# A change to a kernel

A Trainium2 kernel in Tile. Each change is traced through the code before it is run; then its result is given, and at the end why.

## The inputs

From the reference program:

~~~python
D_MODEL = 2048
BATCH = 1
SEQ = 256
DEPTH = 2
CHUNK = 64
N_LEFT_CHUNKS = 8
BAND = (N_LEFT_CHUNKS + 1) * CHUNK
HEAD_DIM = 64
N_HEADS = D_MODEL // HEAD_DIM
D_FF = 4 * D_MODEL
N_A_LAYERS = DEPTH // 2
N_B_LAYERS = DEPTH - N_A_LAYERS
DECAY_LORA = 96
ICLR_LORA = 96
GATE_LORA = 256
REL_CLIP = 256
RMS_EPS = 1e-6
GN_EPS = 64e-5
kernel_name = "rwkv7_yoco_chunk_band_attn_adaln"
_drawn_inputs = setup_inputs
def setup_inputs(seed: int = 0) -> dict:
    key = jax.random.key(seed)
    ks = iter(jax.random.split(key, 64))
    D = D_MODEL
    nrm = lambda shape, s: jax.random.normal(next(ks), shape, jnp.float32) * s
    nA, nB, L = N_A_LAYERS, N_B_LAYERS, DEPTH
    return {
        "x": nrm((BATCH, SEQ, D), 1.0),
        "c": nrm((BATCH, D), 1.0),
        "w_ada": nrm((L, D, 6 * D), 0.5 * D ** -0.5),
        "b_ada": nrm((L, 6 * D), 0.01),
        "g_mix": 1.0 + nrm((L, D), 0.02),
        "g_mlp": 1.0 + nrm((L, D), 0.02),
        "w_up": nrm((L, D, D_FF), D ** -0.5),
        "w_down": nrm((L, D_FF, D), D_FF ** -0.5),
        "rwkv_mu": jax.random.uniform(next(ks), (nA, 6, D), jnp.float32),
        "rwkv_w_r": nrm((nA, D, D), D ** -0.5),
        "rwkv_w_k": nrm((nA, D, D), D ** -0.5),
        "rwkv_w_v": nrm((nA, D, D), D ** -0.5),
        "rwkv_w_o": nrm((nA, D, D), D ** -0.5),
        "rwkv_w0": -1.0 + nrm((nA, D), 0.5),
        "rwkv_w1": nrm((nA, D, DECAY_LORA), D ** -0.5),
        "rwkv_w2": nrm((nA, DECAY_LORA, D), 0.5 * DECAY_LORA ** -0.5),
        "rwkv_a0": nrm((nA, D), 0.5),
        "rwkv_a1": nrm((nA, D, ICLR_LORA), D ** -0.5),
        "rwkv_a2": nrm((nA, ICLR_LORA, D), 0.5 * ICLR_LORA ** -0.5),
        "rwkv_g1": nrm((nA, D, GATE_LORA), D ** -0.5),
        "rwkv_g2": nrm((nA, GATE_LORA, D), GATE_LORA ** -0.5),
        "rwkv_k_k": 0.85 + nrm((nA, D), 0.05),
        "rwkv_k_a": 1.0 + nrm((nA, D), 0.05),
        "rwkv_r_k": nrm((nA, N_HEADS, HEAD_DIM), 0.1),
        "rwkv_ln_w": 1.0 + nrm((nA, D), 0.02),
        "rwkv_ln_b": nrm((nA, D), 0.01),
        "attn_w_q": nrm((nB, D, D), D ** -0.5),
        "attn_w_o": nrm((nB, D, D), D ** -0.5),
        "attn_rel_bias": nrm((nB, N_HEADS, 2 * REL_CLIP + 1), 0.5),
        "w_ada_kv": nrm((D, 2 * D), 0.5 * D ** -0.5),
        "b_ada_kv": nrm((2 * D,), 0.01),
        "g_kv": 1.0 + nrm((D,), 0.02),
        "w_k_shared": nrm((D, D), D ** -0.5),
        "w_v_shared": nrm((D, D), D ** -0.5),
        "g_final": 1.0 + nrm((D,), 0.02),
    }
def setup_inputs(seed=0):
    import zlib
    import numpy as np
    out = dict(_drawn_inputs(seed))
    spreads = {}
    factors = {'g_mix': 5.607,
     'g_mlp': 8.757,
     'rwkv_k_k': 152.824,
     'rwkv_ln_w': 180.298,
     'rwkv_ln_b': 200.0,
     'b_ada_kv': 8.0,
     'g_kv': 53.864,
     'g_final': 24.487,
     'attn_rel_bias': 17.066}
    for name, (base, spread) in spreads.items():
        noise = np.random.default_rng([zlib.crc32(name.encode()), seed]).standard_normal(out[name].shape)
        drawn = base * np.exp(spread * noise) if base else spread * noise
        out[name] = __import__('jax').numpy.asarray(drawn.astype(out[name].dtype))
    for name, factor in factors.items():
        out[name] = (out[name] * factor).astype(out[name].dtype)
    return out
~~~

## The kernel

This version passes the check below. Parts that the changes do not touch are left out, as marked.

~~~python
import math
from contextlib import ExitStack, nullcontext
from itertools import cycle
import numpy as np
import concourse.bacc as _bacc
import concourse.bass as bass
import concourse.tile as tile
from concourse import mybir
from concourse.bass_utils import run_bass_kernel_spmd
F32 = mybir.dt.float32
F32R = mybir.dt.float32r
AF = mybir.ActivationFunctionType
ALU = mybir.AluOpType
AX = mybir.AxisListType
P = 128
D = 2048
T = 256
KT = D // P
DFF = 8192
NQ = 2
FT = DFF // NQ // P
NPAIR = D // P
C = 64
H = C // 2
RMS_EPS = 1e-6
GN_EPS = 64e-5
SCALED = 12
TE = T + 2
HK = 8
VECS = ["g_mix0", "g_mix1", "g_mlp0", "g_mlp1", "g_kv", "g_final",
        "mu0", "mu1", "mu2", "mu3", "mu4", "mu5",
        "w0", "a0", "k_k", "k_a", "r_k", "ln_w", "ln_b"]
VI = {n: i for i, n in enumerate(VECS)}
def _constants():
    i = np.arange(C)
    parts, at = [], {}
    def put(name, a):
        a = np.asarray(a, np.float32)
        if a.shape[0] == C:
            a = np.concatenate([a, a], 0)
        at[name] = (sum(p.shape[1] for p in parts), a.shape[1])
        parts.append(a)
    put("cols", np.tile(np.array([RMS_EPS, GN_EPS, -0.5, 1.0, 1 / 32], np.float32), (P, 1)))
# ... lines 44 to 48 left out
    for l in range(5):
# ... lines 50 to 52 left out
        put(f"lev{l}", np.tile(-m.T[:H, :H].astype(np.float32), (2, 1)))
    put("eye", np.eye(C))
    put("eye_h", np.tile(np.eye(H), (2, 1)))
# ... lines 56 to 59 left out
    put("reset", np.tile((np.arange(T) % C != 0).astype(np.float32), (P, 1)))
    return np.concatenate(parts, 1), at
CST, CST_AT = _constants()
QS = [slice(H * i, H * i + H) for i in range(4)]
C_RMS, C_GN, C_MHALF, C_ONE, C_32ND = range(5)
class Pair:
    EARLY, INV, LATE = 8, 10, 10
    def __init__(self, body, j, v, tw, ta, tg, e01):
        self.b, self.j, self.v, self.tw, self.ta, self.tg, self.e01 = body, j, v, tw, ta, tg, e01
        A, B = slice(0, C), slice(C, P)
        self.heads = ((0, A, B), (1, B, A))
    def s(self, name="s", bufs=10):
        return self.b.pw.tile([P, T], F32, tag=name, bufs=bufs, name=name)
    def big(self, name, bufs):
        return self.b.pw.tile([P, 4, P], F32, tag=name, bufs=bufs, name=name)
    @staticmethod
    def ch(t):
        return t.rearrange("p (c t) -> p c t", t=C)
    def both(self, o, rhs):
        for c in range(4):
            for half in range(2):
                for i, K, S in self.heads:
                    n = i ^ half
                    self.b.mm(o[i][C * n:C * n + C, c, :], self.bkh[K, c, i ^ n, :], rhs[K, c, :],
                                     start=True, stop=True, tile_position=(C * i, C * n))
    def tiles(self, o, lhsT, rhs, pairs):
        for c in range(4):
            for R, K in pairs:
                self.b.mm(o[QS[K], c, :], lhsT[QS[R], c, :], rhs[QS[R], c, :], start=True, stop=True,
                                        tile_position=(H * R, H * K))
    def parts(self, func, src, scale=1.0, eng=None):
        nc, pw = self.b.nc, self.b.pw
        H, L = (pw.tile([P, T], F32R, tag=n, bufs=2, name=n) for n in ("sH", "sL"))
        nc.scalar.activation(H, src, func, scale=scale)
        if func != AF.Copy:
            t = self.s("pt", 2)
            nc.scalar.activation(t, src, func, scale=scale)
            src = t
        (eng or nc.gpsimd).tensor_tensor(out=L, in0=src, in1=H, op=ALU.subtract)
        return H, L
    def head_sums(self, ps, parts):
        for i, t in enumerate(parts):
            self.b.mm(ps, self.b.bones, t, start=(i == 0), stop=(i == 1))
    def early(self):
        b, nc, j, k, r, v, s, ch = self.b, self.b.nc, self.j, self.k, self.r, self.v, self.s, self.ch
        pw, vec, cst, e01 = b.pw, b.vec, b.cst, self.e01
        lw = pw.tile([96, 2, P], F32, tag="lw", bufs=1, name="lw")
        nc.sync.dma_start(out=lw, in_=b.d["lora2"][j, :96, 0:2])
        z = b.psm()
        b.mm(z[:, 0:T], lw[:, 0, :], self.tw, start=True, stop=True)
        b.mm(z[:, T:2 * T], lw[:, 1, :], self.ta, start=True, stop=True)
        sw, a = s(), s()
        for o, at, b0 in ((sw, 0, "w0"), (a, T, "a0")):
# ... lines 113 to 115 left out
        yield
# ... lines 117 to 122 left out
        pss = b.psm()[:, :T]
        self.head_sums(pss, sq)
        cum = s()
        nc.vector.tensor_tensor_scan(out=cum, data0=cst("reset"), data1=sw, initial=0.0, op0=ALU.mult, op1=ALU.add)
        e0, e1 = e01[:, :, 0:C], e01[:, :, 1:C + 1]
        nc.scalar.activation(e1, ch(cum), AF.Exp, scale=-1.0)
        e2 = s()
        nc.scalar.activation(e2, cum, AF.Exp)
        self.pc = pw.tile([P, 4, 1], F32, tag="pc", bufs=5, name="pc")
        nc.gpsimd.tensor_copy(self.pc, e01[:, :, C:C + 1])
        yield
# ... lines 134 to 141 left out
        nc.gpsimd.tensor_tensor(out=bh, in0=a, in1=e2, op=ALU.mult)
        yield
        nc.vector.scalar_tensor_tensor(out=rr, in0=rr, scalar=-0.5, in1=ss, op0=ALU.mult, op1=ALU.mult)
        nc.vector.scalar_tensor_tensor(out=rs, in0=rr, scalar=1.5, in1=rs, op0=ALU.add, op1=ALU.mult)
        kk = s()
        nc.vector.scalar_tensor_tensor(out=kk, in0=k, scalar=vec("k_k", j), in1=rs, op0=ALU.mult, op1=ALU.mult)
        nc.vector.scalar_tensor_tensor(out=km, in0=km, scalar=1.0, in1=k, op0=ALU.add, op1=ALU.mult)
        yield
        kr = self.kr = self.big("kr", 5)
        nc.vector.tensor_tensor(out=kr[:, :, 0:C], in0=ch(kk), in1=e0, op=ALU.mult)
        bkh = self.bkh = pw.tile([P, 4, 2, C], F32, tag="bkh", bufs=3, name="bkh")
        nc.vector.tensor_tensor(out=bkh[:, :, 1, :], in0=ch(bh), in1=ch(kk), op=ALU.mult)
        nc.vector.tensor_tensor(out=kr[:, :, C:P], in0=ch(r), in1=e1, op=ALU.mult)
        yield
        rkp = self.rkp = pw.tile([P, T], F32, tag="rkp", bufs=3, name="rkp")
# ... lines 157 to 160 left out
        for c in range(4):
            for q in range(4):
                i = 1 - q // 2
                K, h = self.heads[i][1], H * (q % 2)
                b.mm(pd[QS[q], c, :], bkh[K, c, 1, h:h + H], kr[K, c, h:h + C], start=True, stop=True,
                                 tile_position=(C * i, H * q))
        near = pw.tile([P, 4, C], F32, tag="da", bufs=2, name="da")
        nc.scalar.copy(near, pd)
        da, u = near[:, :, 0:H], self.half("u", 5)
        self.da, self.u, self.low = da, u, near[:, :, H:C]
# ... lines 171 to 174 left out
    def half(self, name, bufs):
        return self.b.pw.tile([P, 4, H], F32, tag=name, bufs=bufs, name=name)
    def every(self, name):
        return self.b.cst(name).unsqueeze(1).to_broadcast([P, 4, H])
    def turned(self, src):
        t = self.half("tt", 2)
        self.b.nc.vector.transpose(out=t.rearrange("p c t -> p (c t)"), in_=src.rearrange("p c t -> p (c t)"))
        return t
    def wide(self):
        return self.b.pp.tile([P, 4, P], F32, tag="gr", bufs=1, name="gr")
    def block(self):
        return next(self.b.blocks)
    def chain(self):
        return next(self.b.chains)
    def pair_of_banks(self):
        return [t.rearrange("p c k -> p (c k)").rearrange("p (e k) -> p e k", k=C)
                for t in (self.wide(), self.b.psm().rearrange("p (c k) -> p c k", c=4))]
    def invert(self):
# ... lines 193 to 197 left out
        for l in range(1, 6):
            xs = half("xs", 2)
            pi = self.block()
            if l < 5:
                al = half("al", 3)
                nc.gpsimd.tensor_tensor(out=al, in0=da, in1=every(f"lev{l}"), op=ALU.mult)
                self.tiles(pi, al, tt_, [(i, i) for i in range(4)])
                nc.vector.tensor_tensor(out=xs, in0=pi, in1=every("eye_h"), op=ALU.add)
            else:
                for c in range(4):
                    for R, K in down:
                        b.mm(pi[QS[K], c, :], self.low[QS[R], c, :], tt_[QS[R], c, :], start=True,
                                         stop=True, tile_position=(H * R, H * K))
                for i, K in enumerate(QS):
                    if i % 2:
# ... lines 213 to 216 left out
            if l < 5:
                self.tiles(pi, xs, u, [(i, i) for i in range(4)])
                tt_ = turned(pi)
                u = half("u", 5)
                nc.scalar.copy(u, pi)
            else:
                self.tiles(pi, u, xs, up)
                for K in QS[1::2]:
                    nc.scalar.copy(uf[K, :, 0:H], pi[K])
            yield
    def late(self):
        b, nc, j, s, ch, v, cst = self.b, self.b.nc, self.j, self.s, self.ch, self.v, self.b.cst
        kr, u, pc, heads = self.kr, self.u, self.pc, self.heads
        pw, pp = b.pw, b.pp
        X = pw.tile([P, 2, 4, 3, C], F32, tag="X", bufs=2, name="X")
# ... lines 232 to 234 left out
        for i in range(2):
            nc.vector.tensor_tensor(out=X[:, i, :, 0:2, :].rearrange("p c a t -> p c (a t)"), in0=pg[i], in1=ui,
                                    op=ALU.mult)
        G = pw.tile([P, 2, 4, C], F32, tag="G", bufs=2, name="G")
        pt = self.chain()
        for c in range(4):
            for i, K, S in heads:
                b.mm(pt[K, c, :], ch(v)[K, c, :], cst("cen")[K], start=True, stop=True)
        for i, K, S in heads:
            nc.scalar.copy(G[K, i], pt[K])
        dg = pw.tile([P, 4, C], F32, tag="dg", bufs=1, name="dg")
        nc.gpsimd.tensor_tensor(out=dg, in0=cst("eye").unsqueeze(1).to_broadcast([P, 4, C]),
                                in1=pc.to_broadcast([P, 4, C]), op=ALU.mult)
        bn = self.parts(AF.Copy, self.rkp)
        yield
        pa = self.chain()
        for c in range(4):
            for i, K, S in heads:
                b.mm(pa[S, c, :], X[K, i, c, 0, :], G[K, i, c, :], start=True, stop=True)
        for i, K, S in heads:
            nc.scalar.copy(G[S, i], pa[S])
        pt = self.pair_of_banks()
        self.both(pt, dg)
        for c in (1, 2):
            for i, K, S in heads:
                b.mm(pt[i][S, 3 + c, :], kr[K, c, 0:C], cst("eye")[K], start=True, stop=True)
        kT = pw.tile([P, 2, C], F32, tag="kT", bufs=1, name="kT")
        for i, K, S in heads:
            nc.scalar.copy(X[:, i, :, 2, :], pt[i][:, 0:4, :])
            nc.scalar.copy(kT[S], pt[i][S, 4:6, :])
        pbn = pp.tile([P, 2, T], F32, tag="py", bufs=1, name="py")[:, 1, :]
        self.head_sums(pbn, bn)
        nc.vector.tensor_tensor(out=v, in0=pbn, in1=v, op=ALU.mult)
        yield
        pr = self.pair_of_banks()
        for n in range(4):
            for m in range(2):
                for i, K, S in heads:
                    O = S if m == 0 else K
                    b.mm(pr[m][O, n, :], u[S, n, :], X[S, i, n, 1 + m, :], start=True, stop=True,
                                     tile_position=(S.start, O.start))
# ... lines 276 to 279 left out
        Z = pw.tile([P, 3, C], F32, tag="Z", bufs=1, name="Z")
        M = pw.tile([P, 2, C], F32, tag="M", bufs=1, name="M")
        def state(c, ps):
            if c:
                for i, K, S in heads:
                    b.mm(ps[K, 0, :], M[K, c - 1, :], Z[K, c - 1, :], start=True, stop=False)
            for i, K, S in heads:
                b.mm(ps[K, 0, :], X[:, i, c, 2, :], G[:, i, c, :], start=c == 0, stop=True)
            nc.scalar.copy(Z[:, c, :], ps[:, 0, :])
        ps = self.chain()
        for c in (1, 2):
            for i, K, S in heads:
                b.mm(ps[K, c, :], kT[S, c - 1, :], X[S, i, c, 2, :], start=True, stop=True)
        state(0, ps)
        nc.vector.tensor_tensor(out=M, in0=ps[:, 1:3, :], in1=dg[:, 1:3, :], op=ALU.add)
        yield
        state(1, self.chain())
        yield
        state(2, self.chain())
        yield
        pa = self.chain()
        for c in (1, 2, 3):
            for i, K, S in heads:
                b.mm(pa[S, c, :], X[K, i, c, 0, :], G[K, i, c, :], start=c == 1, stop=False)
        for c in (1, 2, 3):
            for i, K, S in heads:
                b.mm(pa[S, c, :], kr[K, c, 0:C], Z[K, c - 1, :], start=False, stop=c == 3)
        for i, K, S in heads:
            nc.scalar.copy(G[S, i, 1:4], pa[S, 1:4])
        yield
        lg = pw.tile([P, 2, P], F32, tag="lg", bufs=1, name="lg")
        nc.sync.dma_start(out=lg, in_=b.d["lora2"][j, :, 2:4])
        pyt = pp.tile([P, 2, T], F32, tag="py", bufs=1, name="py")
        py = pyt[:, 0, :]
# ... lines 314 to 316 left out
        for c in range(4):
            for i, K, S in heads:
                b.mm(ch(py)[K, c, :], G[:, i, c, :], X[:, i, c, 1, :], start=False, stop=c == 3)
        sq = self.parts(AF.Square, py, eng=nc.vector)
        yield
        var, pg = pyt[:, 1, :], pyt[:, 1, :]
        self.head_sums(var, sq)
        rg = s("sl", 3)
# ... lines 325 to 330 left out
        nc.vector.scalar_tensor_tensor(out=rg, in0=v, scalar=b.vec("ln_b", j), in1=rg, op0=ALU.add, op1=ALU.add)
        nc.vector.tensor_tensor(out=v, in0=pg, in1=rg, op=ALU.mult)
        yield
class Body:
    RAW_BUFS = 3
    MLP_RING = 6
    ATT_RING = 3
    W_BUFS = 3
    SLOTS = 5
    _INV = (("invert", 1), ("invert", 0))
    ORDER = ((*_INV, ("late", 1), ("late", 0), ("early", 0)),) * 3 + ((*_INV, ("early", 0), ("late", 0), ("late", 1)),) * 2
    DRAIN_STEPS = (10, 7, 7, 8, 8)
    ADA_SLOTS = (0, 1, 2, 3, 4)
    ADA_DRAIN = ((0, 1, 2, 3, 4),) * 3 + ((0, 1, 2, 3, 4, 4),) * 2
    def __init__(self, ctx, tc, d):
        self.tc, self.nc, self.d, self.ctx = tc, tc.nc, d, ctx
    def cst(self, name, rows=slice(None)):
        o, n = CST_AT[name]
        return self.csts[rows, o:o + n]
    def col(self, i, rows=slice(None)):
        o, _ = CST_AT["cols"]
        return self.csts[rows, o + i:o + i + 1]
    def vec(self, name, kt=None):
        i = VI[name]
        return self.vecs[:, i, :] if kt is None else self.vecs[:, i, kt:kt + 1]
    def raw(self, src, shape=None, ring=None):
        pool, tag, bufs = ring or self.raw_ring()
        t = pool.tile([P, HK * P], F32, tag=tag, bufs=bufs, name=tag)
        if shape is not None:
            t = t.rearrange("p (a b) -> p a b", a=shape)
        self.nc.sync.dma_start(out=t, in_=src)
        return t
    def raw_ring(self):
        self.nraw += 1
        if self.wx is not None and self.nraw % 2:
            return self.wx, "rawx", self.RAW_BUFS
        return self.wp, "raw", self.RAW_BUFS
    def halves(self, raw, lo=0):
        nc = self.nc
        H = self.wp.tile([P, HK, P], F32R, tag="wH", bufs=self.W_BUFS, name="wH")
        L = self.wp.tile([P, HK, P], F32R, tag="wL", bufs=self.W_BUFS, name="wL")
        Hf, Lf = (t.rearrange("p a b -> p (a b)")[:, lo:] for t in (H, L))
        raw = raw[:, lo:]
        nc.scalar.copy(Hf, raw)
        self.nhalf += 1
        eng = nc.gpsimd if self.pool_every and self.nhalf % self.pool_every == 0 else nc.vector
        eng.tensor_tensor(out=Lf, in0=raw, in1=Hf, op=ALU.subtract)
        return H, L
    def weight_part(self, src, lo, hi):
        half, at = lo // HK * HK * P, lo % HK * P
        pool, tag, bufs = self.raw_ring()
        t = pool.tile([P, HK * P], F32, tag=tag, bufs=bufs, name=tag)
        n = at if hi == KT else 0
        self.nc.sync.dma_start(out=t[:, n:], in_=src[:, half + n:half + HK * P])
        return [self.halves(t, n)] * (KT // HK)
    def weight(self, src):
        return [self.halves(self.raw(src[:, i * HK * P:(i + 1) * HK * P])) for i in range(KT // HK)]
    def proj(self, ps, w, a, kts=(0, KT), first=True, last=True):
        nc = self.nc
        for kt in range(*kts):
            H, L = w[kt // HK]
            i = kt % HK
            nc.tensor.matmul(ps, H[:, i, :], a(kt)[:, 0, :], start=(first and kt == 0), stop=False)
            nc.tensor.matmul(ps, H[:, i, :], a(kt)[:, 1, :], start=False, stop=False)
            ins = nc.tensor.matmul(ps, L[:, i, :], a(kt)[:, 0, :], start=False, stop=(last and kt == KT - 1))
        return ins.ins
    def proj2(self, ps, w, a, kts=(0, KT), first=True, last=True):
        nc = self.nc
        for kt in range(*kts):
            H, L = w[kt // HK]
            i = kt % HK
            nc.tensor.matmul(ps, H[:, i, :], a(kt), start=(first and kt == 0), stop=False)
            ins = nc.tensor.matmul(ps[:, 0, :], L[:, i, :], a(kt)[:, 0, :], start=False,
                                   stop=(last and kt == KT - 1))
        return ins.ins
    def new_hl(self):
        return self.hp.tile([P, KT, 2, TE], F32R, tag="aHL", bufs=2, name="aHL")
    def ada_src(self, layer, part):
        if layer == "kv":
            at, w = 2 * 96 + 16 * part, self.d["w_ada_kv"]
        else:
            at, w = 96 * layer + 16 * part, self.d["w_ada"][layer]
        return w[:, part * D:(part + 1) * D], self.bada[:, at:at + KT]
    def ada_work(self, layer, part):
# ... lines 415 to 418 left out
        for half in range(KT // HK):
            self.fin(HK)
            acc = self.wp.tile([P, n_], F32, tag="acc", bufs=1, name="acc")
# ... lines 422 to 433 left out
    def ada_sum(self, acc, dst, half, bias):
        nc = self.nc
        ps = self.psm()[:, :HK]
        for n in range(HK):
            for g in range(0, P, 32):
                self.mm(ps[g:g + 32, n:n + 1], acc[:, n * P + g:n * P + g + 32], self.col(C_ONE),
                                 start=True, stop=True, tile_position=(0, g))
            if n == HK - 1:
                o = slice(half * HK, (half + 1) * HK)
                nc.vector.tensor_tensor(out=dst[:, o], in0=ps, in1=bias[:, o], op=ALU.add)
            yield
    def fin(self, n):
        for _ in range(n):
            next(self.fins, None)
    def ada_all(self):
        for layer, part in [(0, 2), (0, 4), (0, 3), (0, 5), ("kv", 1), ("kv", 0),
                            (1, 1), (1, 0), (1, 2), (1, 4), (1, 3), (1, 5)]:
            yield from self.ada_work(layer, part)
            self.ada_done.add((layer, part))
    def mark(self):
        dve = self.nc.vector.engine
        self.after = next(i for i in reversed(self.nc.cur_bb.bb.instructions) if i.engine == dve)
    def ada(self, n=1):
        with self.tc.issue_after(self.after) if self.after is not None else nullcontext():
            for _ in range(n):
                next(self.adas, None)
    def mm(self, *args, **kw):
        with self.tc.issue_after(self.last_pe()) if self.pinned else nullcontext():
            self.nc.tensor.matmul(*args, **kw)
    def last_pe(self):
        pe = self.nc.tensor.engine
        return next(i for i in reversed(self.nc.cur_bb.bb.instructions) if i.engine == pe)
    def ada_need(self, *keys):
        while not all(k in self.ada_done for k in keys):
            next(self.adas, None)
        self.fin(HK)
    def gain(self, g, key):
        t = self.gains[g] = self.gp.tile([P, KT], F32, name=f"gain_{g}")
        self.nc.vector.scalar_tensor_tensor(out=t, in0=self.mods[key], scalar=1.0, in1=self.vec(g),
                                            op0=ALU.add, op1=ALU.mult)
        return t
    def ss_reset(self):
        self.ss = self.np.tile([P, T], F32, tag="ss", bufs=1, name="ss")
    def ss_add(self, x, n, eng=None):
        nc = self.nc
        if n == 0:
            nc.scalar.activation(self.ss, x, AF.Square)
        else:
            sq = self.scr[:, n % 2, :]
            nc.scalar.activation(sq, x, AF.Square)
            if eng == "apart":
                self.apart = sq
                return
            (eng or nc.gpsimd).tensor_tensor(out=self.ss, in0=self.ss, in1=sq, op=ALU.add)
    def rstd(self, ps=None):
# ... lines 489 to 497 left out
        y = self.np.tile([P, T], F32, tag="rstd", bufs=1, name="rstd")
# ... lines 499 to 504 left out
    def scaled(self, hl, n, x, gain):
        nc = self.nc
        H, L = hl[:, n, 0, 0:T], hl[:, n, 1, 0:T]
        g = gain[:, n:n + 1]
        nc.scalar.activation(H, x, AF.Copy, scale=g)
        nc.vector.scalar_tensor_tensor(out=L, in0=x, scalar=g, in1=H, op0=ALU.mult, op1=ALU.subtract)
    def normed(self, hl, g, rstd, gain, sh):
        nc = self.nc
        ns = range(4 * g, 4 * g + 4)
        t = self.scr
        nc.vector.tensor_tensor(out=t, in0=self.x[:, 4 * g:4 * g + 4, :],
                                in1=rstd.unsqueeze(1).to_broadcast([P, 4, T]), op=ALU.mult)
        for i, n in enumerate(ns):
            for o in (hl[:, n, 0, 0:T], t[:, i, :]):
                nc.scalar.activation(o, t[:, i, :], AF.Identity, scale=gain[:, n:n + 1], bias=sh[:, n:n + 1])
        nc.vector.tensor_tensor(out=hl[:, 4 * g:4 * g + 4, 1, 0:T], in0=t, in1=hl[:, 4 * g:4 * g + 4, 0, 0:T],
                                op=ALU.subtract)
    def shift_col(self, hl, sh):
        nc = self.nc
        H, L = hl[:, :, 0, :], hl[:, :, 1, :]
        s = sh.unsqueeze(2).to_broadcast([P, KT, TE - T])
        nc.scalar.copy(H[:, :, T:TE], s)
        nc.vector.tensor_tensor(out=L[:, :, T:TE], in0=s, in1=H[:, :, T:TE], op=ALU.subtract)
    def split(self, hl, n, src, eng=None):
        nc = self.nc
        H, L = hl[:, n, 0, 0:T], hl[:, n, 1, 0:T]
        nc.scalar.copy(H, src)
        (eng or nc.vector).tensor_tensor(out=L, in0=src, in1=H, op=ALU.subtract)
    def run(self):
        nc, tc, d = self.nc, self.tc, self.d
        ctx = self.ctx
        gp = self.gp = ctx.enter_context(tc.tile_pool(name="gp", bufs=1))
        self.wp = ctx.enter_context(tc.tile_pool(name="wp", bufs=2))
        nc.scalar.preload_act_table_set("natural_log_exp_and_others")
        self.hp = ctx.enter_context(tc.tile_pool(name="hp", bufs=2))
        self.csts = gp.tile([P, CST.shape[1]], F32, name="csts")
        self.vecs = gp.tile([P, len(VECS), KT], F32, name="vecs")
        self.bada = gp.tile([P, 2 * 96 + 32], F32, name="bada")
        self.ct = gp.tile([P, KT], F32, name="ct")
        nc.scalar.dma_start(out=self.ct, in_=d["c"])
        self.mods, self.gains = {}, {}
        for layer in (0, 1, "kv"):
            for part in range(2 if layer == "kv" else 6):
                self.mods[(layer, part)] = gp.tile([P, KT], F32, name=f"mod_{layer}_{part}")
        self.nhalf, self.pool_every = 0, 0
        self.nraw, self.wx, self.pinned = 0, None, False
        self.after = self.apart = None
# ... lines 552 to 556 left out
        with ExitStack() as st:
            self.np = st.enter_context(tc.tile_pool(name="npl", bufs=1, side="right", reuse_waits="tile"))
            xp = st.enter_context(tc.tile_pool(name="xp", bufs=1, side="right", reuse_waits="tile"))
            self.wx = st.enter_context(tc.tile_pool(name="wx1", bufs=1, side="right", reuse_waits="tile"))
            self.scr = self.np.tile([P, 4, T], F32, name="scr")
            self.x = xp.tile([P, KT, T], F32, name="x")
# ... lines 563 to 568 left out
            with ExitStack() as s2:
                pp = s2.enter_context(tc.tile_pool(name="ps_m0", bufs=2, space=bass.MemoryType.PSUM, reuse_waits="tile"))
                self.psm = lambda: pp.tile([P, 512], F32, tag="m", bufs=2, name="m")
                hkv = self.mlp(s2, pp, 0, hl, (0, 3), "g_kv", ("kv", 1), ("kv", 0))
            with ExitStack() as s2:
                pp = s2.enter_context(tc.tile_pool(name="ps_at", bufs=2, space=bass.MemoryType.PSUM, reuse_waits="tile"))
                self.psm = lambda: pp.tile([P, 512], F32, tag="m", bufs=1, name="m")
# ... lines 576 to 578 left out
            with ExitStack() as s2:
                pp = s2.enter_context(tc.tile_pool(name="ps_m1", bufs=2, space=bass.MemoryType.PSUM, reuse_waits="tile"))
                self.psm = lambda: pp.tile([P, 512], F32, tag="m", bufs=2, name="m")
# ... lines 582 to 587 left out
    def layer_a(self, st, sp):
        nc, tc, d = self.nc, self.tc, self.d
        pa = st.enter_context(tc.tile_pool(name="pa", bufs=1))
        v = pa.tile([P, KT, T], F32, name="v")
        tw = pa.tile([96, T], F32, name="tw")
        ta = pa.tile([96, T], F32, name="ta")
        tg = pa.tile([P, 2, T], F32, name="tg")
        with ExitStack() as s1:
            pp = s1.enter_context(tc.tile_pool(name="ps_a", bufs=2, space=bass.MemoryType.PSUM))
            self.psm = lambda: pp.tile([P, 512], F32, tag="m", bufs=1, name="m")
            s2 = s1.enter_context(ExitStack())
            ph = s2.enter_context(tc.tile_pool(name="ph", bufs=1))
            self.wx = s2.enter_context(tc.tile_pool(name="wx0", bufs=1))
            s3 = s2.enter_context(ExitStack())
            pb = self.np = s3.enter_context(tc.tile_pool(name="pb", bufs=1))
            self.scr = pb.tile([P, 4, T], F32, name="scr")
            h = ph.tile([P, KT, T + 1], F32, name="h")
# ... lines 605 to 610 left out
            crep = pb.tile([P, KT, 32], F32, name="crep")
            nc.vector.tensor_copy(crep, self.ct.unsqueeze(2).to_broadcast([P, KT, 32]))
            nc.vector.memset(h[:, :, 0:1], 0.0)
            gain = self.gp.tile([P, KT], F32, name="gain_g_mix0")
            def ada_load(m):
                raws = {}
                for part in (1, 0):
                    for a in range(KT // HK):
                        raw = raws[part, a] = pb.tile([P, HK, P], F32, tag="rawa", bufs=6, name="rawa")
                        nc.sync.dma_start(out=raw, in_=d["w_ada0"][m, part, a])
                return raws
            def ada_products(m):
                raws = ada_load(m) if m else raws0
                ps = self.psm().rearrange("p (i n) -> p i n", i=4)
                for part in (1, 0):
                    for kt in range(KT):
                        g = 32 * (kt % 4)
                        nc.tensor.matmul(ps[g:g + 32, part, :], crep[:, kt, :], raws[part, kt // HK][:, kt % HK, :],
                                         start=(part == 1 and kt < 4), stop=(part == 0 and kt >= KT - 4),
                                         tile_position=(0, g))
                t = pb.tile([P, 2, P], F32, tag="adat", bufs=1, name="adat")
                nc.scalar.copy(t, ps[:, 0:2, :])
                return ps[:, 2, :], t
# ... lines 634 to 647 left out
            pss = pp.tile([P, 2, T], F32, tag="t", bufs=1, name="t")[:, 0, :]
# ... lines 649 to 657 left out
            def diff(n):
                xx = ph.tile([P, T], F32, tag="xx", bufs=2, name="xx")
                (nc.gpsimd if n > 1 else nc.vector).tensor_tensor(out=xx, in0=h[:, n, 0:T], in1=h[:, n, 1:T + 1],
                                                                  op=ALU.subtract)
                return xx
            def behind():
                return tc.issue_after(self.last_pe())
            def mixed(m, n, xx):
                t = ph.tile([P, T], F32, tag="mix", bufs=4, name="mix")
                nc.vector.scalar_tensor_tensor(out=t, in0=xx, scalar=self.vec(f"mu{m}", n),
                                               in1=h[:, n, 1:T + 1], op0=ALU.mult, op1=ALU.add)
                return t
            xv, xk = self.new_hl(), self.new_hl()
            pv = [pp.tile([P, 2, T], F32, tag=f"v{i}", bufs=1, name=f"v{i}") for i in range(4)]
            pl = [pp.tile([P, 2, T], F32, tag=f"l{i}", bufs=1, name=f"l{i}") for i in range(2)]
            def v_part_weight(n):
                return self.halves(self.raw(d["w_v"][n // 4, n % 4])) if n < KT else None
            def v_part(g, i, tag="t"):
                H, L = self.v_next
                ps = pp.tile([P, 2, T], F32, tag=tag, bufs=1, name="t")
# ... lines 678 to 690 left out
            for n in range(KT):
                lw = pb.tile([P, 448], F32, tag="lw1", bufs=3, name="lw1")
# ... lines 693 to 706 left out
                H, L = self.halves(raw)
# ... lines 708 to 751 left out
        with ExitStack() as s1:
            pw = self.pw = s1.enter_context(tc.tile_pool(name="pw", bufs=1, reuse_waits="tile"))
            pp = self.pp = sp.enter_context(tc.tile_pool(name="ps_b", bufs=1, space=bass.MemoryType.PSUM,
                                                         reuse_waits="tile"))
            si = ExitStack()
            pi = si.enter_context(tc.tile_pool(name="ps_i", bufs=1, space=bass.MemoryType.PSUM, reuse_waits="tile"))
            iv = pi.tile([P, 4, 4, C // 2], F32, name="iv")
            chn = pp.tile([P, 2, 4, C], F32, name="chn")
            self.blocks = cycle(iv[:, i] for i in range(4))
            self.chains = cycle(chn[:, i] for i in range(2))
            self.psm = lambda: pp.tile([P, 512], F32, tag="ms", bufs=2, name="ms")
            e01 = [pw.tile([P, 4, C + 1], F32, name=f"e01_{i}") for i in range(2)]
            self.bones = pw.tile([P, P], F32R, name="bones")
            self.uf = [pw.tile([P, 4, C], F32, name=f"uf_{i}") for i in range(2)]
# ... lines 766 to 770 left out
            def proj_steps(pr):
                for dst, hl in (("k", xk), ("r", xr)):
# ... lines 773 to 776 left out
                    ps = pp.tile([P, 2, T], F32, tag="pj", bufs=2, name="pj")
                    for kt in range(KT):
# ... lines 779 to 783 left out
                        if kt == KT - 1:
                            t = pw.tile([P, T], F32, tag=dst, bufs=2, name=dst)
# ... lines 786 to 789 left out
            def out_steps():
# ... lines 791 to 793 left out
                for n, lo, hi in todo + [(n, 0, HK) for n in range(4, 8)]:
                    if n % 2 == 0 and lo == 0:
                        if n == 4:
                            si.close()
                            ps = sp.enter_context(tc.tile_pool(name="ps_o", bufs=1, space=bass.MemoryType.PSUM,
                                                               reuse_waits="tile")).tile([P, 2 * T], F32, name="o")
                        else:
                            tag = "gr" if n > 4 else "pj"
                            ps = pp.tile([P, 2 * T], F32, tag=tag, bufs=1 + (tag == "pj"), name="o")
# ... lines 803 to 816 left out
            for p in range(NPAIR + span - 1):
# ... lines 818 to 833 left out
                for slot in range(self.SLOTS):
                    order = sorted(live, key=lambda g: self.ORDER[slot].index(g[3]))
                    for gens in (order, [dense]):
                        with nullcontext() if gens is order else tc.issue_after(self.last_pe()):
                            for g in gens:
                                while g[2] * self.SLOTS < g[1] * (slot + 1):
                                    next(g[0], None)
                                    g[2] += 1
                        if gens is order:
                            self.mark()
                            if slot == 3:
                                self.fin(HK)
# ... lines 846 to 852 left out
    def out_proj(self, pp, wname, hl, gate, g, sc, sh, begun=()):
# ... lines 854 to 858 left out
        for n0 in range(0, KT, 2):
            sums = []
            self.mark()
            for n in (n0, n0 + 1):
# ... lines 863 to 869 left out
                else:
                    ps = pp.tile([P, 2, T], F32, tag="pj", bufs=2, name="pj")
# ... lines 872 to 885 left out
    def mlp(self, st, pp, layer, hl, up_sh, g, sc, sh):
        nc, tc, d = self.nc, self.tc, self.d
        hp = st.enter_context(tc.tile_pool(name=f"hid{layer}", bufs=1, reuse_waits="tile"))
# ... lines 889 to 891 left out
        for q in range(NQ):
            hid = []
            for f in range(FT):
# ... lines 895 to 897 left out
                ps = pp.tile([P, 2, T], F32, tag="pj", bufs=3, name="pj")
                t = hp.tile([P, T], F32, tag="t", bufs=2, name="t")
# ... lines 900 to 912 left out
                if f < FT - KT:
                    h = hp.tile([P, 2, T], F32R, tag="hHL", bufs=FT - KT + 1, name="hHL")
# ... lines 915 to 934 left out
            for n in range(KT):
                self.mark()
                ps = pp.tile([P, 2, T], F32, tag="pj", bufs=3, name="pj")
# ... lines 938 to 960 left out
    def ada_tick(self, i, n, of):
        self.ada((i + 1) * n // of - i * n // of)
    def attention(self, st, pp, hkv):
        nc, tc, d = self.nc, self.tc, self.d
        pk = st.enter_context(tc.tile_pool(name="pat", bufs=1, reuse_waits="tile"))
        self.ada_ring = (pk, "rawt", self.ATT_RING)
        ks = pk.tile([P, KT, T], F32, name="ks")
        vt = pk.tile([P, KT, 2, P], F32, name="vt")
        full = self.new_hl()
        def project(wsrc, hl, dst, ada, between=()):
            between = iter(between)
            self.mark()
            w = self.weight(wsrc)
            ps = pp.tile([P, 2, T], F32, tag="pj", bufs=2, name="pj")
            for kt in range(0, KT, 4):
                ins = self.proj2(ps, w, lambda kt: hl[:, kt, :, 0:T], (kt, kt + 4))
                with tc.issue_after(ins):
                    next(between, lambda: None)()
            nc.scalar.copy(dst, ps[:, 0, :])
            nc.vector.tensor_tensor(out=dst, in0=ps[:, 1, :], in1=dst, op=ALU.add)
            self.ada(ada)
        self.ada_need((1, 1), (1, 0))
        gain = self.gain("g_mix1", (1, 1))
        for j in range(KT):
            if j < SCALED:
                self.mark()
                w = self.weight(d["w_k_shared"][j])
                ps = pp.tile([P, 2, T], F32, tag="pj", bufs=2, name="pj").rearrange("p i t -> p (i t)")
# ... lines 989 to 991 left out
                b = pk.tile([P, 1], F32, tag="b", bufs=2, name="b")
# ... lines 993 to 1005 left out
        def token_major(j, t):
            pt = self.psm().rearrange("p (a b) -> p a b", b=P)
            for tt in range(2):
                nc.tensor.transpose(pt[:, tt, :], t[:, tt * P:(tt + 1) * P], self.cst("ident"))
            nc.scalar.copy(vt[:, j, :, :], pt[:, 0:2, :])
        none = lambda: None
        turn = none
        for j in range(KT):
            t = pk.tile([P, T], F32, tag="q", bufs=3, name="vf")
# ... lines 1015 to 1020 left out
        def scores(j, q):
            out = []
            for hd in range(2):
                K = slice(C * hd, C * hd + C)
                bias = pk.tile([P, 384], F32, tag="bias", bufs=3, name="bias")
# ... lines 1026 to 1028 left out
                S = pp.tile([P, 512], F32, tag="S", bufs=2, name="S")
                nc.tensor.matmul(S[:, 0:P], q[K, 0:P], ks[K, j, 0:P], start=True, stop=True)
                nc.tensor.matmul(S[:, P:384], q[K, P:T], ks[K, j, :], start=True, stop=True)
                s = pk.tile([P, 384], F32, tag="s", bufs=4, name="s")
                nc.vector.scalar_tensor_tensor(out=s, in0=S[:, 0:384], scalar=C ** -0.5, in1=bias,
                                               op0=ALU.mult, op1=ALU.add)
                m = pk.tile([P, 4], F32, tag="mx", bufs=4, name="mx")
# ... lines 1036 to 1044 left out
        def weighted(j, probs):
            po = pp.tile([P, T], F32, tag="po", bufs=1, name="po")
            sTs = []
            for s in probs:
                pT = pp.tile([P, 512], F32, tag="pT", bufs=2, name="pT")
                for i in range(3):
                    nc.tensor.transpose(pT[:, i * P:(i + 1) * P], s[:, i * P:(i + 1) * P], self.cst("ident"))
                sT = pk.tile([P, 384], F32, tag="sT", bufs=2, name="sT")
# ... lines 1053 to 1055 left out
            for hd, sT in enumerate(sTs):
                K = slice(C * hd, C * hd + C)
# ... lines 1058 to 1062 left out
        for j in range(KT + 2):
            before = last
            last = weighted(j - 2, probs.pop(j - 2)) if j >= 2 else iter(())
            def score():
                if 0 < j <= KT:
                    probs[j - 1] = scores(j - 1, qs.pop(j - 1))
            rest, step = (lambda: next(before, None)), (lambda: next(last, None))
            if j < KT:
                qs[j] = pk.tile([P, T], F32, tag="q", bufs=3, name="q")
# ... lines 1072 to 1077 left out
def _cols(a):
    return np.ascontiguousarray(np.asarray(a).reshape(-1, KT, P).transpose(2, 0, 1))
def _pack(w):
    w = np.asarray(w)
    kb, nb = w.shape[0] // D, w.shape[1] // P
    w = w.reshape(kb, KT, P, nb, P).transpose(0, 3, 2, 1, 4)
    return np.ascontiguousarray(w).reshape(kb * nb, P, D)
# ... lines 1085 to 1126 left out
def build(arrays):
    nc = _bacc.Bacc("TRN2", target_bir_lowering=False, num_devices=1)
    d = {n: nc.dram_tensor(n, a.shape, F32, kind="ExternalInput").ap() for n, a in arrays.items()}
    d["out"] = nc.dram_tensor("out", (P, KT, T), F32, kind="ExternalOutput").ap()
    with tile.TileContext(nc) as tc, ExitStack() as ctx:
        Body(ctx, tc, d).run()
    if not nc.is_finalized():
        nc.finalize()
    return nc
def kernel(**inputs):
    arrays = _arrange(**inputs)
    nc = build(arrays)
    r = run_bass_kernel_spmd(nc, [arrays], core_ids=[0])
    out = np.asarray(r.results[0]["out"])
    return out.transpose(1, 0, 2).reshape(D, T).T[None].copy()
~~~

## The check

Each version is built for the chip and then run in the instruction-level simulator with its race detector on. The run must end, and the outputs must be finite and agree with the reference within bounds. A version can fail by a data race, a semaphore race, a deadlock, NaN or inf, wrong values, a read of memory that it has not written, or a refusal by the build. The simulator fills memory that was never written with NaN and refuses most reads of bytes that still belong to an earlier tile. Tile gives a tile its slot at its first write; tiles of one tag take their slots in the order in which the code first writes them, while other ready work may be reordered; a deadlock over slots is found when the kernel is built. The race detector takes semaphore waits and drains, with what follows from them, as order. Queue order serves between TensorE's matmuls and transposes, except in the row-tile case below; on another engine it does not order a compute instruction's write after an earlier compute instruction's read, whatever the distance. It also counts as data races, when nothing orders them, two engines on one PSUM bank and 32-partition quadrant, reads included; two matmuls from different row tiles of one tiling mode into one bank and quadrant; and two Pool instructions in which different Q7 cores both read or both write the same 16 partitions, the cores being counted from each operand's start partition. A wait on an engine's compute instruction covers its earlier compute instructions. Most reads of SBUF or PSUM bytes last written under another tensor's name are refused, padding included.

## Change 1, to the kernel above

~~~diff
--- before.py
+++ after.py
@@ -81,7 +81,7 @@
                 for i, K, S in self.heads:
                     n = i ^ half
                     self.b.mm(o[i][C * n:C * n + C, c, :], self.bkh[K, c, i ^ n, :], rhs[K, c, :],
-                                     start=True, stop=True, tile_position=(C * i, C * n))
+                              start=True, stop=True, tile_position=(C * i, C * n))
     def tiles(self, o, lhsT, rhs, pairs):
         for c in range(4):
             for R, K in pairs:
@@ -108,12 +108,14 @@
         z = b.psm()
         b.mm(z[:, 0:T], lw[:, 0, :], self.tw, start=True, stop=True)
         b.mm(z[:, T:2 * T], lw[:, 1, :], self.ta, start=True, stop=True)
+        yield
         sw, a = s(), s()
         for o, at, b0 in ((sw, 0, "w0"), (a, T, "a0")):
             nc.vector.tensor_scalar(out=o, in0=z[:, at:at + T], scalar1=vec(b0, j), scalar2=-80.0,
                                     op0=ALU.add, op1=ALU.max)
             nc.scalar.activation(o, o, AF.Exp, scale=-1.0)
         yield
+        yield
         sq = self.parts(AF.Square, k, vec("k_k", j))
         for o in (sw, a):
             nc.scalar.activation(o, o, AF.Ln, bias=b.col(C_ONE))
@@ -122,6 +124,7 @@
         yield
         pss = b.psm()[:, :T]
         self.head_sums(pss, sq)
+        yield
         cum = s()
         nc.vector.tensor_tensor_scan(out=cum, data0=cst("reset"), data1=sw, initial=0.0, op0=ALU.mult, op1=ALU.add)
         e0, e1 = e01[:, :, 0:C], e01[:, :, 1:C + 1]
@@ -130,6 +133,7 @@
         nc.scalar.activation(e2, cum, AF.Exp)
         self.pc = pw.tile([P, 4, 1], F32, tag="pc", bufs=5, name="pc")
         nc.gpsimd.tensor_copy(self.pc, e01[:, :, C:C + 1])
+        yield
         yield
         rs, ss, rr = s(), s(), s()
         nc.vector.tensor_scalar(out=ss, in0=pss, scalar1=1e-24, scalar2=None, op0=ALU.max)
@@ -141,17 +145,20 @@
         bh = s()
         nc.gpsimd.tensor_tensor(out=bh, in0=a, in1=e2, op=ALU.mult)
         yield
+        yield
         nc.vector.scalar_tensor_tensor(out=rr, in0=rr, scalar=-0.5, in1=ss, op0=ALU.mult, op1=ALU.mult)
         nc.vector.scalar_tensor_tensor(out=rs, in0=rr, scalar=1.5, in1=rs, op0=ALU.add, op1=ALU.mult)
         kk = s()
         nc.vector.scalar_tensor_tensor(out=kk, in0=k, scalar=vec("k_k", j), in1=rs, op0=ALU.mult, op1=ALU.mult)
         nc.vector.scalar_tensor_tensor(out=km, in0=km, scalar=1.0, in1=k, op0=ALU.add, op1=ALU.mult)
         yield
+        yield
         kr = self.kr = self.big("kr", 5)
         nc.vector.tensor_tensor(out=kr[:, :, 0:C], in0=ch(kk), in1=e0, op=ALU.mult)
         bkh = self.bkh = pw.tile([P, 4, 2, C], F32, tag="bkh", bufs=3, name="bkh")
         nc.vector.tensor_tensor(out=bkh[:, :, 1, :], in0=ch(bh), in1=ch(kk), op=ALU.mult)
         nc.vector.tensor_tensor(out=kr[:, :, C:P], in0=ch(r), in1=e1, op=ALU.mult)
+        yield
         yield
         rkp = self.rkp = pw.tile([P, T], F32, tag="rkp", bufs=3, name="rkp")
         nc.vector.scalar_tensor_tensor(out=rkp, in0=r, scalar=vec("r_k", j), in1=km, op0=ALU.mult, op1=ALU.mult)
@@ -164,6 +171,7 @@
                 K, h = self.heads[i][1], H * (q % 2)
                 b.mm(pd[QS[q], c, :], bkh[K, c, 1, h:h + H], kr[K, c, h:h + C], start=True, stop=True,
                                  tile_position=(C * i, H * q))
+        yield
         near = pw.tile([P, 4, C], F32, tag="da", bufs=2, name="da")
         nc.scalar.copy(near, pd)
         da, u = near[:, :, 0:H], self.half("u", 5)
@@ -202,12 +210,14 @@
                 al = half("al", 3)
                 nc.gpsimd.tensor_tensor(out=al, in0=da, in1=every(f"lev{l}"), op=ALU.mult)
                 self.tiles(pi, al, tt_, [(i, i) for i in range(4)])
+                yield
                 nc.vector.tensor_tensor(out=xs, in0=pi, in1=every("eye_h"), op=ALU.add)
             else:
                 for c in range(4):
                     for R, K in down:
                         b.mm(pi[QS[K], c, :], self.low[QS[R], c, :], tt_[QS[R], c, :], start=True,
                                          stop=True, tile_position=(H * R, H * K))
+                yield
                 for i, K in enumerate(QS):
                     if i % 2:
                         nc.scalar.mul(xs[K], pi[K], -1.0)
@@ -216,11 +226,13 @@
             pi = self.block()
             if l < 5:
                 self.tiles(pi, xs, u, [(i, i) for i in range(4)])
+                yield
                 tt_ = turned(pi)
                 u = half("u", 5)
                 nc.scalar.copy(u, pi)
             else:
                 self.tiles(pi, u, xs, up)
+                yield
                 for K in QS[1::2]:
                     nc.scalar.copy(uf[K, :, 0:H], pi[K])
             yield
@@ -232,14 +244,15 @@
         ui = cst("ui").unsqueeze(1).to_broadcast([P, 4, P])
         pg = [self.wide(), b.psm().rearrange("p (c k) -> p c k", c=4)]
         self.both(pg, kr)
+        pt = self.chain()
+        for c in range(4):
+            for i, K, S in heads:
+                b.mm(pt[K, c, :], ch(v)[K, c, :], cst("cen")[K], start=True, stop=True)
+        yield
         for i in range(2):
             nc.vector.tensor_tensor(out=X[:, i, :, 0:2, :].rearrange("p c a t -> p c (a t)"), in0=pg[i], in1=ui,
                                     op=ALU.mult)
         G = pw.tile([P, 2, 4, C], F32, tag="G", bufs=2, name="G")
-        pt = self.chain()
-        for c in range(4):
-            for i, K, S in heads:
-                b.mm(pt[K, c, :], ch(v)[K, c, :], cst("cen")[K], start=True, stop=True)
         for i, K, S in heads:
             nc.scalar.copy(G[K, i], pt[K])
         dg = pw.tile([P, 4, C], F32, tag="dg", bufs=1, name="dg")
@@ -251,19 +264,20 @@
         for c in range(4):
             for i, K, S in heads:
                 b.mm(pa[S, c, :], X[K, i, c, 0, :], G[K, i, c, :], start=True, stop=True)
-        for i, K, S in heads:
-            nc.scalar.copy(G[S, i], pa[S])
         pt = self.pair_of_banks()
         self.both(pt, dg)
         for c in (1, 2):
             for i, K, S in heads:
                 b.mm(pt[i][S, 3 + c, :], kr[K, c, 0:C], cst("eye")[K], start=True, stop=True)
+        pbn = pp.tile([P, 2, T], F32, tag="py", bufs=1, name="py")[:, 1, :]
+        self.head_sums(pbn, bn)
+        yield
+        for i, K, S in heads:
+            nc.scalar.copy(G[S, i], pa[S])
         kT = pw.tile([P, 2, C], F32, tag="kT", bufs=1, name="kT")
         for i, K, S in heads:
             nc.scalar.copy(X[:, i, :, 2, :], pt[i][:, 0:4, :])
             nc.scalar.copy(kT[S], pt[i][S, 4:6, :])
-        pbn = pp.tile([P, 2, T], F32, tag="py", bufs=1, name="py")[:, 1, :]
-        self.head_sums(pbn, bn)
         nc.vector.tensor_tensor(out=v, in0=pbn, in1=v, op=ALU.mult)
         yield
         pr = self.pair_of_banks()
@@ -272,7 +286,8 @@
                 for i, K, S in heads:
                     O = S if m == 0 else K
                     b.mm(pr[m][O, n, :], u[S, n, :], X[S, i, n, 1 + m, :], start=True, stop=True,
-                                     tile_position=(S.start, O.start))
+                         tile_position=(S.start, O.start))
+        yield
         for m in (1, 0):
             for i, K, S in heads:
                 nc.scalar.mul(X[S, i, :, 1 + m, :], pr[m][S if m == 0 else K, 0:4, :], -1.0)
@@ -285,17 +300,18 @@
                     b.mm(ps[K, 0, :], M[K, c - 1, :], Z[K, c - 1, :], start=True, stop=False)
             for i, K, S in heads:
                 b.mm(ps[K, 0, :], X[:, i, c, 2, :], G[:, i, c, :], start=c == 0, stop=True)
+            yield
             nc.scalar.copy(Z[:, c, :], ps[:, 0, :])
         ps = self.chain()
         for c in (1, 2):
             for i, K, S in heads:
                 b.mm(ps[K, c, :], kT[S, c - 1, :], X[S, i, c, 2, :], start=True, stop=True)
-        state(0, ps)
+        yield from state(0, ps)
         nc.vector.tensor_tensor(out=M, in0=ps[:, 1:3, :], in1=dg[:, 1:3, :], op=ALU.add)
         yield
-        state(1, self.chain())
-        yield
-        state(2, self.chain())
+        yield from state(1, self.chain())
+        yield
+        yield from state(2, self.chain())
         yield
         pa = self.chain()
         for c in (1, 2, 3):
@@ -304,6 +320,7 @@
         for c in (1, 2, 3):
             for i, K, S in heads:
                 b.mm(pa[S, c, :], kr[K, c, 0:C], Z[K, c - 1, :], start=False, stop=c == 3)
+        yield
         for i, K, S in heads:
             nc.scalar.copy(G[S, i, 1:4], pa[S, 1:4])
         yield
@@ -317,10 +334,12 @@
         for c in range(4):
             for i, K, S in heads:
                 b.mm(ch(py)[K, c, :], G[:, i, c, :], X[:, i, c, 1, :], start=False, stop=c == 3)
+        yield
         sq = self.parts(AF.Square, py, eng=nc.vector)
         yield
         var, pg = pyt[:, 1, :], pyt[:, 1, :]
         self.head_sums(var, sq)
+        yield
         rg = s("sl", 3)
         nc.scalar.activation(rg, var, AF.Ln, scale=1.0 / C, bias=b.col(C_GN))
         nc.scalar.activation(rg, rg, AF.Exp, scale=-0.5)
@@ -328,6 +347,7 @@
         yield
         for i in range(2):
             b.mm(pg, lg[:, i, :], self.tg[:, i, :], start=(i == 0), stop=(i == 1))
+        yield
         nc.vector.scalar_tensor_tensor(out=rg, in0=v, scalar=b.vec("ln_b", j), in1=rg, op0=ALU.add, op1=ALU.add)
         nc.vector.tensor_tensor(out=v, in0=pg, in1=rg, op=ALU.mult)
         yield
@@ -833,16 +853,20 @@
                 dense = live.pop()
                 for slot in range(self.SLOTS):
                     order = sorted(live, key=lambda g: self.ORDER[slot].index(g[3]))
-                    for gens in (order, [dense]):
-                        with nullcontext() if gens is order else tc.issue_after(self.last_pe()):
-                            for g in gens:
-                                while g[2] * self.SLOTS < g[1] * (slot + 1):
-                                    next(g[0], None)
-                                    g[2] += 1
-                        if gens is order:
-                            self.mark()
-                            if slot == 3:
-                                self.fin(HK)
+                    steps = [range(-(-g[1] * slot // self.SLOTS), -(-g[1] * (slot + 1) // self.SLOTS)) for g in order]
+                    for g, n in zip(order, steps):
+                        if n:
+                            next(g[0])
+                    for g, n in zip(order, steps):
+                        for _ in range(2 * len(n) - 1):
+                            next(g[0])
+                    self.mark()
+                    if slot == 3:
+                        self.fin(HK)
+                    with tc.issue_after(self.last_pe()):
+                        while dense[2] * self.SLOTS < dense[1] * (slot + 1):
+                            next(dense[0], None)
+                            dense[2] += 1
                     self.lazy = True
                     if p >= 2:
                         self.ada(self.ADA_SLOTS.count(slot) if p < NPAIR else self.ADA_DRAIN[p - NPAIR].count(slot))
~~~

### Trace

1. The hunks, in order.
- `both`: indentation only.
- `early`: eight new `yield`s, three of them right after a matmul group (`z`, `pss` in tag "ms"; `pd`).
- `invert`: one `yield` after each matmul group into `pi`, a block of the PSUM tile `iv`.
- `late` step 1: the `pt` matmuls (tile `chn`) move ahead of the `X` products.
- `late` step 2: the `pbn` sums (tag "py") move up, the copy `G[S, i]` moves down.
- `late` remaining steps: a `yield` after each matmul group; `state` becomes a generator.
- Slot loop: every live generator first runs one half step, then each runs its remaining `2 * len(n) - 1` halves; `next` loses its default.

2. Which steps share a slot? The lines that fill `live` are left out. The loop runs `NPAIR + span - 1` trips, `DRAIN_STEPS` has five entries, and `ORDER` names five stages beside `dense`. That fits one pair per trip and six stages: projection, early, invert 0, invert 1, late 0, late 1. With `INV, LATE = 10, 10` over two stages, `g[1]` is 5, one step per slot. Stage 0 runs step s+1 in slot s, stage 1 runs step s+6. `early` has `g[1]` = 8: bounds 0, 2, 4, 5, 7, 8.

3. Can `next(g[0])` run off the end? `late` needs 20 yields: ten are added, nine old ones are printed, and the tenth would be line 279, left out. `invert` adds two per level, ten in all, with one old yield per level printed and lines 213 to 216 left out. `early` adds eight to six printed ones; lines 157 to 160 and 171 to 174 are left out. The additions equal 8, 10, 10, the constants of the passing code, so no shortfall shows in the printed lines.

4. Slot deadlock in PSUM tags? Tag "ms" has two slots. Slot 0: `pg[1]` of late 0 and `z` of early, two live tiles, both read in the second halves. Slot 1: `pt[1]` and `pss`; `pss` is read in early step 4, the same slot. Slot 2: `pr[1]`. Slot 3: `self.fin(HK)` runs after all halves. Tag "gr" (one slot) serves late steps 1, 2, 3 only, one per slot. Tag "py" (one slot): `pbn` is written and last read (`out=v, in0=pbn`) in slot 1; `pyt` is first written in slot 2 and last read in slot 4. The allocation of `pd` is left out. No tag needs more than it has.

5. SBUF tags. "sH"/"sL" have two slots: `bn` and early's `sq` are written in slot 0 and read in the first halves of slot 1; late's `sq` comes in slot 2. `xs`, `u`, `X`, `G`, `Z`, `M`, `kT`, `dg` are all written in second halves, in the old generator order. `al` moves to the first halves and is consumed there. The moved `pt` matmuls read `v` and `cen`, both written before `late`. Nothing is read before its writer.

6. Is a block of `chn` overwritten before its read? `self.chains` cycles over two blocks. Slot 0: late 1 `state(2)` and late 0 `pt`. Slot 1: the two `pa`. Slots 3 and 4: one printed user each. Two users take the two different blocks, and both reads precede the next slot's matmuls. `chn` is 2 × 4 × 64 × 4 = 2048 bytes, one bank, so a `start=True` of one user clears the other's bits; each accumulation group (`start=c == 1 ... stop=c == 3`, and both loops of `state`) ends inside its own half step, and the data stays. The sums are intact.

7. Row tiles on `chn`. Slot 0: `M[K, c - 1, :]` into `ps[K, 0, :]`, then `ch(v)[K, c, :]` into `pt[K, c, :]`: rows K to partitions K in both. Slot 1: both `pa[S, c, :]` groups take rows K to partitions S. Between slots the ScalarE copies read the bank, and Tile orders same-bank pairs of two engines, so the change of mapping is covered by waits.

8. Blocks of `iv`. The tile is 4 × 4 × 32 × 4 = 2048 bytes, one bank for all four blocks. Each slot takes two blocks, invert 1 first (`_INV`), and both are read in the second halves, so no block is overwritten early. Steps 1 to 5 are levels 1a, 1b, 2a, 2b, 3a; steps 6 to 10 are 3b, 4a, 4b, 5a, 5b. Slots 0 to 2 pair two `tiles(..., [(i, i) ...])` calls: row tile i writes quadrant i in both.

9. Slot 3 pairs level 5a with level 2b. Level 5a issues `b.mm(pi[QS[K], c, :], self.low[QS[R], c, :], ..., tile_position=(H * R, H * K))` over `down`, whose definition is left out. Is R different from K? `self.low` is `near[:, :, H:C]`, from `kr[K, c, h:h + C]` with `h = H * (q % 2)`. For even q these are columns 32 to 63 of the k half, the off-diagonal block; for odd q they are columns 64 to 95, the `r` half. So R is even. The result is read by `if i % 2: nc.scalar.mul(xs[K], pi[K], -1.0)`, odd K. An even row tile therefore writes quadrants 1 and 3.

10. What follows it on TensorE? In the passing code that `nc.scalar.mul` read the bank next, and invert 0's matmuls waited for it, which ordered them after the `down` matmuls. Now the new `yield` sits before the read, and the first loop calls invert 0 at once: `self.tiles(pi, xs, u, [(i, i) for i in range(4)])`, row tile 1 into quadrant 1, row tile 3 into quadrant 3, with the same 32 × 32 tiling and the same bank. Its operands `xs` and `u` date from slots 2 and 1, and the last reads of `iv` are from slot 2, so no wait covers the slot 3 `down` matmuls. Queue order alone remains, and the check excludes it across row tiles. The Trainium skill, page "PSUM — Partial Sum Buffer", states that different row tiles may not access one bank at the same time and that software must synchronise them. The pair is unordered.

11. When does it first occur? By the staging of step 2, pair 0 is in invert 1 and pair 1 in invert 0 at trip p = 3, slot 3; it repeats on every trip up to the one where pair 15 is in invert 0. Slot 4 pairs level 5b over `up` (left out) with level 3a and may add a second such pair.

12. Weighing. No build refusal, slot deadlock or unwritten read appears in the printed lines; a missing yield would stop the build first, but the counts match. The row-tile conflict on `iv` holds on every schedule, given the staging and the parity of `down` inferred from printed lines. The version should build and then be flagged with a data race in the bank of `iv`.

Verdict before the run: it fails with a data race (chance of passing: 12 in 100).

### Result

The version failed with a data race.

~~~text
PsumBankConflict: PSUM bank conflict (core 0): PE WRITE(iv_2487) and the earlier PE WRITE(iv_2487) both use PSUM bank 7, partitions 32-63, and nothing orders them: the earlier instruction is PE instruction #1947 and engine PE is only synchronized with PE instructions through #1931. PSUM collision: two Tensor Engine matmuls from different row tiles (stationary operands at SBUF partitions 0 and 32, tiling mode 32x32) write the same PSUM bank quadrant (partitions 32-63 and 32-63) without ordering. The PE array runs different row tiles of one tiling mode concurrently; on trn2 this is NRT error 1004 (PSUM_COLLISION) at 4 or more fp32 columns per matmul and silently wrong sums at 1-2 columns.
Prior Instruction I-3301 :  PE Matmult out=[dt.float32@iv_2487_set+16864:[[512, 32], [1, 32]]] in=[dt.float32@tt_3261_set+96:[[128, 32], [1, 32]], dt.float32@da_2743_set+224:[[256, 32], [1, 32]]] start_tensor_calc=True stop_tensor_calc=True tile_size=(32, 32) tile_position=(0, 32) 
Current Instruction I-3304 :  PE Matmult out=[dt.float32@iv_2487_set+16384:[[512, 32], [1, 32]]] in=[dt.float32@u_3185_set+4096:[[128, 32], [1, 32]], dt.float32@xs_3242_set+4096:[[128, 32], [1, 32]]] start_tensor_calc=True stop_tensor_calc=True tile_size=(32, 32) tile_position=(32, 32) 
~~~

## Trying a fix

Step 10 found this fault. Prior I-3301 (PE #1947, `tile_position=(0, 32)`) is a level 5a `down` product; current I-3304, at (32, 32), is invert 0's `xs`/`u` product in `iv`, with PE synchronized only through #1931. The repair tried here puts the ScalarE read back between them.

~~~diff
--- before.py
+++ after.py
@@ -218,5 +218,4 @@
                         b.mm(pi[QS[K], c, :], self.low[QS[R], c, :], tt_[QS[R], c, :], start=True,
                                          stop=True, tile_position=(H * R, H * K))
-                yield
                 for i, K in enumerate(QS):
                     if i % 2:
@@ -232,4 +231,5 @@
                 nc.scalar.copy(u, pi)
             else:
+                yield
                 self.tiles(pi, u, xs, up)
                 yield
~~~

The `nc.scalar.mul` reads now end invert 1's first half, so invert 0's writes wait for them and hence for `down`. The added `yield` keeps twenty halves and the order of `block()` calls. Level 5b stays split: its `xs` operand is written at odd quadrants and its result read there, so `up` likely keeps row and column tile equal. The left-out allocation of `pd` and the late stages, which the stopped run had not reached, remain the main risk. Chance of passing: 77 in 100.

The patched version passed the check.

The run confirms that the fault is gone and that no other shows; the patched version was not run on a chip. The patch cures it: a semaphore-backed read again separates the two groups. It gives up the split of level 5a, whose second half is now empty, so invert 0's first products wait for that read. The forecast's `up` and the place of the old `yield` after the reads rested on left-out lines; the pass fits both.

## Why change 1 failed

The rule, stated alike in the message and in the Trainium skill page "PSUM — Partial Sum Buffer": two matmuls from different row tiles of one tiling mode must not write one bank and quadrant without synchronisation.

In the passing kernel the ScalarE read of `pi` stood between the two groups, and the later matmuls waited for it. A chip is exposed to the fault too: the page reports error 1004 from 4 fp32 columns per matmul, and these write 32 (chip not run).

The trace in hindsight. Steps 9 and 10 decided it. One clause is false: step 4 says that tag "gr" serves late steps 1, 2 and 3 only, while the printed `out_steps` also takes it (`tag = "gr" if n > 4 else "pj"`); the reported fault does not rest on it.

Step 9 inferred the parity of the left-out `down`; the message bears it out with a product of `down` at `tile_position=(0, 32)`, row tile 0 into quadrant 1. Steps 2 and 11 inferred the staging from left-out lines. The message fits it: five blocks taken on the trip before, then two per slot, give blocks 3 and 0 in slot 3. Step 3 rested on unprinted yields; the build went through, so none is missing.

Step 11's possible second pair did not show: level 5b stays split beside level 3a in the patched version, which passed. This fits an `up` that keeps row and column tile equal, though its definition is left out. That version also keeps the `chn` ordering of steps 6 and 7, and it passed in the simulator.

To carry over. When a change moves a PSUM read away from between two matmul groups that share a bank, list each group's `tile_position` pairs. If two row tiles of one tiling mode reach the same quadrant, check what wait still orders them.
